# A change to a kernel

A Trainium2 kernel in Tile. Each change is traced through the code before it is run; then its result is given, and at the end why.

## The inputs

From the reference program:

~~~python
D_MODEL = 1024
BATCH = 1
SEQ = 512
DEPTH = 1
CTX_LEN = 256
GRID_W = 64
EPS = 1e-6
MIX_WIDTH = D_MODEL
GLA_WIDTH = MIX_WIDTH // 2
DIFF_WIDTH = MIX_WIDTH - GLA_WIDTH
GLA_HEADS = 4
GLA_DV = GLA_WIDTH // GLA_HEADS
GLA_DK = GLA_DV // 2
GLA_QK = GLA_HEADS * GLA_DK
GLA_GATE_RANK = 16
GLA_GATE_NORM = 16.0
GLA_CHUNK = 64
DIFF_HEADS = 4
DIFF_DV = DIFF_WIDTH // DIFF_HEADS
DIFF_DH = DIFF_DV // 2
ROPE_BASE = 10000.0
ROPE_AXIS_DIM = DIFF_DH // 2
Q_BLOCK = 128
FFN_HIDDEN = ((8 * D_MODEL // 3 + 255) // 256) * 256
IN_SIZES = (GLA_QK, GLA_QK, GLA_WIDTH, GLA_WIDTH, 2 * GLA_GATE_RANK, DIFF_WIDTH, DIFF_WIDTH, DIFF_WIDTH)
W_IN_COLS = sum(IN_SIZES)
CHUNK = 64
D_FF = 2816
A_HEADS = 8
A_HEAD_DIM = 64
A_Q_W = A_HEADS * A_HEAD_DIM
IDX_HEADS = 8
IDX_DIM = 64
TOPK_MAX = 256
B_HEADS = 8
QK_NOPE = 64
QK_ROPE = 32
V_DIM = 64
Q_LORA = 384
KV_LORA = 256
B_V_W = B_HEADS * V_DIM
ROPE_THETA = 10000.0
NUM_BUCKETS = 32
MAX_DISTANCE = 128
IN_COLS = sum(IN_SIZES_2)
def setup_inputs(seed=0):
    out = dict(first_inputs(seed))
    for name, value in second_inputs(seed + 1).items():
        if name != "x":
            out[name + "_2"] = value
    return out
def setup_inputs(seed=0):
    import zlib
    import numpy as np
    out = dict(_drawn_inputs(seed))
    spreads = {}
    factors = {'b_mod': 3.929,
     'norm1_g': 8.0,
     'gla_gate_bias': 8.0,
     'gla_norm_g': 8.0,
     'diff_q_norm_g': 8.0,
     'diff_k_norm_g': 8.0,
     'diff_lambda_q': 8.0,
     'diff_lambda_k': 8.0,
     'diff_norm_g': 36.022,
     'norm2_g': 8.0,
     'b_ada_2': 4.072,
     'g_ffn1_2': 8.0,
     'g_mix_2': 7.828,
     'g_cq_2': 8.0,
     'w_uq_2': 3.414,
     'g_ckv_2': 8.0,
     'w_uk_2': 3.861,
     'rel_bias_2': 20.722,
     'g_ffn2_2': 7.447}
    for name, (base, spread) in spreads.items():
        noise = np.random.default_rng([zlib.crc32(name.encode()), seed]).standard_normal(out[name].shape)
        drawn = base * np.exp(spread * noise) if base else spread * noise
        out[name] = __import__('jax').numpy.asarray(drawn.astype(out[name].dtype))
    for name, factor in factors.items():
        out[name] = (out[name] * factor).astype(out[name].dtype)
    return out
~~~

## The kernel

This version passes the check below. Parts that the changes do not touch are left out, as marked.

~~~python
from contextlib import ExitStack
from itertools import islice
import numpy as np
import concourse.bass as bass
import concourse.tile as tile
from concourse import mybir
from concourse._compat import with_exitstack
F32 = mybir.dt.float32
F32R = mybir.dt.float32r
BF16 = mybir.dt.bfloat16
I32 = mybir.dt.int32
U8 = mybir.dt.uint8
AF = mybir.ActivationFunctionType
ALU = mybir.AluOpType
AX = mybir.AxisListType
NT = 512
NCX = 256
KD = 8
EPS = 1e-6
BIG = 1.0e30
TAKEN = -3.0e38
LEVELS = (64, 32, 16, 8, 4, 2, 1)
GROUPS = ((0, 5), (5, 5), (10, 5), (15, 7))
NHID = 22
NA, NE, ND = 14, 4, 20
PG, PB, PC = 2, 4, 2
def _bucket_steps():
    n_at = list(range(0, 8)) + [8, 12, 16, 23, 32, 46, 64, 91]
    order, steps = [15], [-float(1 << 30)]
    for b in range(14, -1, -1):
        order.append(b)
        steps.append(-(n_at[b + 1] - 1.0))
    for b in range(1, 16):
        order.append(16 + b)
        steps.append(float(n_at[b]))
    return order, steps
def _constants():
    p = np.arange(128)
    cols = {}
    cols["ident"] = np.eye(128)
    perm = np.zeros((128, 128))
    perm[p, p ^ 16] = 1.0
    cols["perm"] = perm
    cols["dmask"] = (np.arange(32)[None, :] == (p % 32)[:, None]) * 1.0
    t = np.arange(NT)
    row, col = (t // 64).astype(np.float32), (t % 64).astype(np.float32)
    inv = (np.float32(10000.0) ** (-np.arange(16, dtype=np.float32) / np.float32(16))).astype(np.float32)
    f = np.arange(64)
    ang = (np.where((f // 32)[None, :] == 0, row[:, None], col[:, None]) * inv[f % 16][None, :]).astype(np.float32)
    sgn = np.where((f // 16) % 2 == 1, 1.0, -1.0)[None, :]
    tok = lambda a: a.reshape(4, 128, 64).transpose(1, 0, 2).reshape(128, 256)
    cols["cos"] = tok(np.cos(ang.astype(np.float64)))
    cols["sin"] = tok(np.sin(ang.astype(np.float64)) * sgn)
# ... lines 54 to 72 left out
    cols["chunkkey"] = ck
    return {k: np.ascontiguousarray(v, np.float32) for k, v in cols.items()}
_CONST_A = ("ident", "perm", "dmask", "freq", "steps", "q4mask")
def _feat(v):
    v = np.asarray(v)
    v = v.reshape(v.shape[:-1] + (v.shape[-1] // 128, 128))
    return np.moveaxis(v, -1, 0)
def _rows(w, kt):
    w = np.asarray(w)
    m = w.shape[1] // 128
    return np.ascontiguousarray(w.reshape(kt, 128, m, 128).transpose(2, 1, 0, 3)).reshape(m, 128, kt * 128)
def _modw(w):
    w = np.asarray(w)
    n = w.shape[1] // 1024
    return np.ascontiguousarray(w.reshape(8, 128, n, 8, 4, 32).transpose(2, 0, 1, 4, 3, 5)).reshape(n, 8, 128, 1024)
_SMALLS = (
    ("norm1_g", 8), ("norm2_g", 8), ("g_ffn1", 8), ("g_mix", 8), ("g_ffn2", 8), ("g_final", 8),
    ("b_mod", 48), ("b_ada", 72), ("gate_bias", 4), ("gla_norm", 1),
    ("diff_norm", 1), ("rb", 8), ("rb_prev", 8),
)
def pack(inp):
    g = {k: np.asarray(v) for k, v in inp.items()}
    out = {}
    out["xT"] = np.ascontiguousarray(g["x"][0].reshape(NT, 8, 128).transpose(2, 1, 0))
    out["ctxT"] = np.ascontiguousarray(g["ctx"][0].reshape(NCX, 8, 128).transpose(2, 1, 0))
    sm = {}
    out["c3"] = np.stack([_feat(g["c"][0]), _feat(g["c_ctx"]), _feat(g["c_2"][0])], axis=1).reshape(128, 24)
    for a, b in (("norm1_g", "norm1_g"), ("norm2_g", "norm2_g"), ("g_ffn1", "g_ffn1_2"), ("g_mix", "g_mix_2"),
                 ("g_ffn2", "g_ffn2_2"), ("b_mod", "b_mod"), ("b_ada", "b_ada_2")):
        sm[a] = _feat(g[b][0])
    out["g_lat"] = np.ascontiguousarray(np.broadcast_to(np.concatenate([g["g_cq_2"][0], g["g_ckv_2"][0]])[None], (128, 640)))
    sm["g_final"] = _feat(g["g_final_2"])
    sm["gate_bias"] = _feat(g["gla_gate_bias"][0].reshape(-1))
    sm["gla_norm"] = _feat(g["gla_norm_g"][0])
    swap = np.arange(64) ^ 16
    gq_, gk_ = g["diff_q_norm_g"][0], g["diff_k_norm_g"][0]
    lq, lk = (g[n][0].reshape(128) for n in ("diff_lambda_q", "diff_lambda_k"))
    out["diff_rows"] = np.ascontiguousarray(np.broadcast_to(np.concatenate([gq_, gq_[swap], gk_, gk_[swap], lq, lk])[None], (128, 512)))
    sm["diff_norm"] = _feat(g["diff_norm_g"][0])
    order, _ = _bucket_steps()
    rb = np.zeros((32, 8), np.float32)
    rp = np.zeros((32, 8), np.float32)
    for t in range(31):
        rb[t] = g["rel_bias_2"][order[t]]
        if t:
            rp[t] = g["rel_bias_2"][order[t - 1]]
    sm["rb"] = np.tile(rb, (4, 1))
    sm["rb_prev"] = np.tile(rp, (4, 1))
    out["smalls"] = np.ascontiguousarray(np.concatenate([sm[n].reshape(128, w) for n, w in _SMALLS], axis=1))
    cst = _constants()
    out["const_a"] = np.ascontiguousarray(np.concatenate([cst[n] for n in _CONST_A], axis=1))
    out["const_rope"] = np.ascontiguousarray(np.concatenate([cst["cos"], cst["sin"]], axis=1))
    out["const_gla"] = np.ascontiguousarray(np.concatenate([cst["levels"]], axis=1))
    out["const_seg"] = cst["seg"]
    out["const_chunk"] = np.ascontiguousarray(np.concatenate([cst["chunkrow"], cst["chunkkey"]], axis=1))
    out["pos"] = g["positions_2"].reshape(1, NT)
    out["w_mod"] = _modw(g["w_mod"][0][:, 2048:])
    w = g["w_mod"][0][:, :2048].reshape(8, 128, 2, 2, 512)
    out["w_mod0"] = np.ascontiguousarray(w.transpose(3, 0, 1, 2, 4)).reshape(2, 8, 128, 1024)
    out["w_ada"] = _modw(g["w_ada_2"][0])
    w = g["w_in"][0]
    gq, gk, gv, gr, gd, dq, dk, dv = np.split(w, np.cumsum([256, 256, 512, 512, 32, 512, 512])[:7], axis=1)
    out["w_fm"] = _rows(np.concatenate([gk, gq, gr], axis=1), 8)
    out["w_gd"] = np.ascontiguousarray(np.tile(gd.reshape(8, 128, 32).transpose(1, 0, 2), (1, 1, 4))).reshape(128, 1024)
    def tokw(v, per):
        kt, n = v.shape[0] // 128, v.shape[1]
        return np.ascontiguousarray(v.reshape(kt // per, per, 128, n).transpose(0, 2, 1, 3)).reshape(kt // per, 128, per * n)
    for nm, v in (("gv", gv), ("dq", dq), ("dk", dk), ("dv", dv)):
        out["w_" + nm] = tokw(v, 2)
    gu = np.zeros((2, 16, 2, 2, 128), np.float32)
    up = g["gla_gate_up"][0].reshape(2, 16, 2, 128)
    for z in range(2):
        gu[z, :, z] = up[z]
    out["gate_up"] = np.ascontiguousarray(gu.reshape(32, 4, 128).transpose(1, 0, 2)).reshape(128, 128)
    out["w_out"] = _rows(g["w_out"][0], 8)
    def ffn(a, b, name):
        t = _rows(a, 8)
        out[name + "_in"] = np.ascontiguousarray(t.reshape(2, NHID, 128, 1024).transpose(1, 2, 0, 3)).reshape(NHID, 128, 2048)
        for i, (k0, n) in enumerate(GROUPS):
            out[f"{name}_out{i}"] = _rows(b[k0 * 128:(k0 + n) * 128], n)
    ffn(g["w_ffn_in"][0], g["w_ffn_out"][0], "f0")
    ffn(g["w_ffn1_in_2"][0], g["w_ffn1_down_2"][0], "f1")
    ffn(g["w_ffn2_in_2"][0], g["w_ffn2_down_2"][0], "f2")
# ... lines 156 to 160 left out
    out["w_ckv"] = tokw(ckv, 4)
    uq = g["w_uq_2"][0].reshape(384, 8, 96)
    out["w_uq"] = _rows(np.concatenate([uq[:, :, 64:].reshape(384, 256), uq[:, :, :64].reshape(384, 512)], axis=1), 3)
    out["w_uk"] = _rows(g["w_uk_2"][0], 2)
    out["w_uv"] = tokw(g["w_uv_2"][0], 2)
# ... lines 166 to 170 left out
def kernel_body(ctx: ExitStack, tc: tile.TileContext, A: dict, out: bass.AP, dbg=None):
    nc = tc.nc
    V, SC, PE, GP = nc.vector, nc.scalar, nc.tensor, nc.gpsimd
    const = ctx.enter_context(tc.tile_pool(name="const", bufs=1))
    sp = ctx.enter_context(tc.tile_pool(name="s", bufs=1))
    sq_p = ctx.enter_context(tc.tile_pool(name="sq", bufs=5))
    wr = ctx.enter_context(tc.tile_pool(name="wr", bufs=3))
    wh = ctx.enter_context(tc.tile_pool(name="wh", bufs=8))
    wl = ctx.enter_context(tc.tile_pool(name="wl", bufs=8))
    dram = ctx.enter_context(tc.tile_pool(name="dram", bufs=1, space=bass.MemoryType.DRAM))
    tiny = ctx.enter_context(tc.tile_pool(name="tiny", bufs=10))
    ps_p = ctx.enter_context(tc.tile_pool(name="ps", bufs=1, space=bass.MemoryType.PSUM))
    def S(name, dt=F32):
        return sp.tile([128, 1024], dt, tag="a", name=name, bufs=NA)
    def E(name, dt=F32):
        return sp.tile([128, 1024], dt, tag="e", name=name, bufs=NE)
    def D(name, dt=F32):
        return sp.tile([128, 1024], dt, tag="d", name=name, bufs=ND)
    def SQ(name):
        return sq_p.tile([128, 256], F32, tag="sq", name=name)
    def T(name, n=4, dt=F32):
        t = tiny.tile([128, 16], dt, tag="t", name=name)
        return t[:, :n]
    def M(name, n=8):
        t = tiny.tile([128, 16], F32, tag="m", name=name, bufs=8)
        return t[:, :n]
    def G(name="g"):
        return ps_p.tile([128, 512], F32, tag="g", name=name, bufs=PG)
    def B(name="a"):
        return ps_p.tile([128, 512], F32, tag="b", name=name, bufs=PB)
    def C(name="c"):
        return ps_p.tile([128, 512], F32, tag="c", name=name, bufs=PC)
    def see(name, ap):
        if dbg is not None and name in dbg:
            nc.sync.dma_start(out=dbg[name], in_=ap)
    c3 = const.tile([128, 24], F32, name="c3")
    nc.sync.dma_start(out=c3, in_=A["c3"])
    widths = {"ident": 128, "perm": 128, "dmask": 32, "freq": 16, "steps": 1, "q4mask": 32}
    ca = const.tile([128, sum(widths.values())], F32, name="ca")
    nc.sync.dma_start(out=ca, in_=A["const_a"])
    cs, o = {}, 0
    for n in _CONST_A:
        cs[n] = ca[:, o:o + widths[n]]
        o += widths[n]
    ident = cs["ident"]
    smalls = const.tile([128, sum(w for _, w in _SMALLS)], F32, name="smalls")
    sm, o = {}, 0
    for n, w in _SMALLS:
        sm[n] = smalls[:, o:o + w]
        o += w
    xs = []
    def x_tiles(src, queue):
        xs[:] = [D(f"x{i}") for i in range(4)]
        for i in range(4):
            queue.dma_start(out=xs[i], in_=src[:, 2 * i:2 * i + 2, :])
    def xk(k):
        return xs[k // 2][:, (k % 2) * 512:(k % 2) * 512 + 512]
    nc.sync.dma_start(out=smalls, in_=A["smalls"])
    x_tiles(A["xT"], nc.sync)
    cT = [S(f"cT{i}") for i in range(2)]
    for i in range(2):
        nc.sync.dma_start(out=cT[i], in_=A["ctxT"][:, 4 * i:4 * i + 4, :])
    wm = {}
    def load_mod0(hq):
        for k in range(KD):
            wm[hq, k] = S("wm")
            nc.sync.dma_start(out=wm[hq, k], in_=A["w_mod0"][hq, k])
    load_mod0(0)
    ones = const.tile([128, 128], F32, name="ones")
    V.memset(ones, 1.0)
    csil = const.tile([128, 24], F32, name="csil")
    SC.activation(csil, c3, AF.Silu)
    modx = const.tile([128, 48], F32, name="modx")
    modc = const.tile([128, 16], F32, name="modc")
    mod2 = const.tile([128, 72], F32, name="mod2")
    def mod_raw(src):
        raw = wr.tile([128, 1024], F32, tag="raw", name="raw")
        nc.sync.dma_start(out=raw, in_=src)
        return raw
    def mod_close(ps, dst, bias):
        t = SQ("modt")
        q8 = lambda a: a.rearrange("p (q r) -> p q r", r=32)
        V.tensor_tensor(q8(t), q8(ps), cs["dmask"].unsqueeze(1).to_broadcast([128, 8, 32]), op=ALU.mult)
        r = T("modr", 8)
        V.tensor_reduce(r, q8(t), axis=AX.X, op=ALU.add)
        V.tensor_tensor(dst, r, bias, op=ALU.add)
    def mod_mm(p, lhsT, src, first, last):
        for g in range(4):
            PE.matmul(p[32 * g:32 * g + 32, :256], lhsT=lhsT, rhs=src[:, 256 * g:256 * g + 256],
                      start=first, stop=last, tile_position=(0, 32 * g))
    def mod_vec(src, ci, dst, bias, pool=False, late=0):
        acc = D("macc")
        for k in range(KD):
            raw = mod_raw(src[k])
            c = csil[:, ci * 8 + k:ci * 8 + k + 1]
            if pool:
                SC.activation(raw if k else acc, raw, AF.Copy, scale=c)
# ... lines 268 to 280 left out
        def __init__(self, tiles, width):
            self.tiles, self.width = tiles, width
        def __getitem__(self, key):
            i = key[1].start // self.width
            o = i * self.width
            return self.tiles[i][:, key[1].start - o:key[1].stop - o]
    def split_w(raw, n, eng=None):
        hi = wh.tile([128, 512], F32R, tag="hi", name="hi")
        lo = wl.tile([128, 512], F32R, tag="lo", name="lo")
        SC.copy(hi[:, :n], raw)
        (eng or V).tensor_tensor(lo[:, :n], raw, hi[:, :n].bitcast(F32), op=ALU.subtract)
        return hi, lo
    def load_raw(src, n):
        raw = wr.tile([128, 1024], F32, tag="raw", name="raw")
        nc.sync.dma_start(out=raw[:, :n], in_=src)
        return raw
    def load_w(src, n, eng=None, width=512, raw=None):
        raw = load_raw(src, n) if raw is None else raw
        ts = [split_w(raw[:, o:min(o + width, n)], min(width, n - o), eng) for o in range(0, n, width)]
        return tuple(Pieces(t, width) for t in zip(*ts))
    def mm3(ps, whi, wlo, xh, xl, first, last):
        PE.matmul(ps, lhsT=whi, rhs=xh, start=first, stop=False)
        PE.matmul(ps, lhsT=whi, rhs=xl, start=False, stop=False)
        PE.matmul(ps, lhsT=wlo, rhs=xh, start=False, stop=last)
    def mul(w, kt, ps, f, ks=None):
        hi, lo = w
        for k in ks or range(kt):
            c = slice(k * 128, k * 128 + 128)
            xh, xl = f(k)
            mm3(ps, hi[:, c], lo[:, c], xh, xl, k == 0, k == kt - 1)
    def half(f, hf):
        return lambda k: tuple(a[:, hf * 256:hf * 256 + 256] for a in f(k))
    def proj(src, kt, jobs, eng=None):
        w = load_w(src, kt * 128, eng)
        for ps, f in jobs:
            mul(w, kt, ps, f)
    def proj_halves(srcs, kt, outs, f):
        ws = [load_w(s, kt * 128) for s in srcs]
        for hf in range(2):
            for k in range(kt):
                c = slice(k * 128, k * 128 + 128)
                xh, xl = f(hf)(k)
                for (hi, lo), ps in zip(ws, outs):
                    mm3(ps[:, hf * 256:hf * 256 + 256], hi[:, c], lo[:, c], xh, xl, k == 0, k == kt - 1)
    lates = []
    def proj_tok(src, kt, per, n, toks, raw=None):
        us = [load_w(src[u], per * n, GP if u == 3 else None, 512, None if u else raw) for u in range(kt // per)]
        for f, evac in toks:
            ps = G("ptok")
            for k in range(kt):
                xh, xl = f(k)
                hi, lo = us[k // per]
                c = slice((k % per) * n, (k % per) * n + n)
                PE.matmul(ps[:, :n], lhsT=xh, rhs=hi[:, c], start=k == 0, stop=False)
                PE.matmul(ps[:, :n], lhsT=xh, rhs=lo[:, c], start=False, stop=False)
# ... lines 336 to 342 left out
    def emit(*gens):
        for g in gens:
            for _ in g:
                pass
    def chain(*gens):
        for g in gens:
            yield from g
    def step(g, n):
        for _ in islice(g, n):
            pass
    def pipeline(units, fill=None, n=0):
        live, units = [], iter(units)
# ... lines 355 to 366 left out
    def split(dst_hi, dst_lo, src):
        SC.copy(dst_hi, src)
        V.tensor_tensor(dst_lo, src, dst_hi.bitcast(F32), op=ALU.subtract)
    def rsq_cols(s, n, inv):
        h, y, t = T("rsh", n), T("rsy", n), T("rst", n)
        V.tensor_scalar(h, s, 0.5 * inv, 0.5 * EPS, op0=ALU.mult, op1=ALU.add)
        V.tensor_scalar(y.bitcast(I32), h.bitcast(I32), -0.5, 1593268703.0 - 2147483648.0, op0=ALU.mult, op1=ALU.add)
        for _ in range(3):
            for i in range(n):
                c = slice(i, i + 1)
                V.scalar_tensor_tensor(t[:, c], y[:, c], h[:, c], y[:, c], op0=ALU.mult, op1=ALU.mult)
            V.scalar_tensor_tensor(y, t, 1.5, y, op0=ALU.subtract, op1=ALU.mult)
        return y
    def rsq(v, n):
        y, t = T("rsy", n), T("rst", n)
        V.tensor_scalar(y.bitcast(I32), v.bitcast(I32), -0.5, 1597463007.0, op0=ALU.mult, op1=ALU.add)
        for _ in range(3):
            V.scalar_tensor_tensor(t, y, -0.5, y, op0=ALU.mult, op1=ALU.mult)
            V.tensor_tensor(t, t, v, op=ALU.mult)
            V.scalar_tensor_tensor(y, t, 1.5, y, op0=ALU.add, op1=ALU.mult)
        return y
    def add_square(acc, hf, k):
        t = SQ("nsq") if k else acc
        SC.activation(t, xh_(hf)(k), AF.Square)
        if k:
            V.tensor_tensor(acc, acc, t, op=ALU.add)
    def norm_factor(acc):
        ps = C("nps")
        for t in range(2):
            PE.matmul(ps[:, t:t + 1], lhsT=acc[:, t * 128:t * 128 + 128], rhs=ones[:, 0:1], start=True, stop=True)
        y = rsq_cols(ps[:, 0:2], 2, 1.0 / 1024)
        dg = SQ("ndg")
        V.tensor_tensor(dg.rearrange("p (t i) -> p t i", t=2), ident.unsqueeze(1).to_broadcast([128, 2, 128]),
                        y.unsqueeze(2).to_broadcast([128, 2, 128]), op=ALU.mult)
        pr = C("nbc")
        PE.matmul(pr[:, :256], lhsT=ones, rhs=dg, start=True, stop=True)
        return pr[:, :256]
    def modulated(ks, src, r, gs, sh, dst):
        for k in ks:
            hi, lo, *t = dst(k)
            t = t[0] if t else SQ("mt")
            V.scalar_tensor_tensor(t, src(k), gs[:, k:k + 1], r, op0=ALU.mult, op1=ALU.mult)
            SC.activation(hi, t, AF.Identity, bias=sh[:, k:k + 1])
            V.scalar_tensor_tensor(lo, t, sh[:, k:k + 1], hi.bitcast(F32), op0=ALU.add, op1=ALU.subtract)
    def gains(g, scale, name):
        t = const.tile([128, 8], F32, name=name)
        V.scalar_tensor_tensor(t, scale, 1.0, g, op0=ALU.add, op1=ALU.mult)
        return t
    def pair(t):
        return t[:, 0:512], t[:, 512:1024]
    def xh_(hf):
        return lambda k: xk(k)[:, hf * 256:hf * 256 + 256]
    def norm_x(g, scale, sh, name):
        h, gs = [], []
        def go(hf, acc):
            if not h:
                gs.append(gains(g, scale, name))
                h.extend(D(f"h{k}", F32R) for k in range(KD))
            r = norm_factor(acc)
            modulated(range(KD), xh_(hf), r, gs[0], sh, half(lambda k: pair(h[k]), hf))
        return (lambda k: pair(h[k])), go
    def add_out(ps, m, gate, hf=None):
        x = xk(m) if hf is None else xh_(hf)(m)
        V.scalar_tensor_tensor(x, ps, gate[:, m:m + 1], x, op0=ALU.mult, op1=ALU.add)
    def out_gemm(srcs, kt, f2, gate, after, halves=False, fill=0, last=None):
        if not halves:
            ms = range(4 if after is not None else KD)
            two = [(load_w(srcs[m], kt * 128), G("dn")) for m in range(2)]
            for ks in (range(kt - 1), range(kt - 1, kt)):
                for w, ps in two:
                    mul(w, kt, ps, f2(None), ks)
            for m in ms:
                if m < 2:
# ... lines 440 to 471 left out
    def by_half(f):
        return lambda hf: f if hf is None else half(f, hf)
    background = []
    def bg():
        while background:
            try:
                next(background[0])
                return
            except StopIteration:
                background.pop(0)
    def norm_f(g, scale, sh, name):
        N, tt, misc_ = {}, {}, []
        def go(hf, acc):
            if not misc_:
                misc_.append(gains(g, scale, name))
                dsh = const.tile([128, 4], F32, name=name + "d")
                V.tensor_tensor(dsh, sh[:, 4:8], sh[:, 0:4], op=ALU.subtract)
                misc_.append(dsh)
            for kh in range(2):
                tt[kh, hf] = S(f"tt{kh}{hf}")
                N[kh, hf] = [D(f"hq{kh}{hf}", F32R) for _ in range(2)]
            r = norm_factor(acc)
            def dst(k):
                c = slice((k % 4) * 256, (k % 4) * 256 + 256)
                hi, lo = N[k // 4, hf]
                return hi[:, c], lo[:, c], tt[k // 4, hf][:, c]
            modulated(range(KD), xh_(hf), r, misc_[0], sh, dst)
        def combine():
            dsh = misc_[1]
            c = lambda j: slice(j * 256, j * 256 + 256)
            t11, t12, t21, t22 = tt[0, 0], tt[0, 1], tt[1, 0], tt[1, 1]
            def done(key, t, eng):
                hi, lo = N[key] = [S("hs", F32R) for _ in range(2)]
                SC.copy(hi, t)
                eng.tensor_tensor(lo, t, hi.bitcast(F32), op=ALU.subtract)
# ... lines 507 to 517 left out
        def f(hf):
            def at_(k):
                c = slice((k % 4) * 256, (k % 4) * 256 + 256)
                return tuple(a[:, c] for a in N[k // 4, hf])
            return at_
        return (N, f, combine), go
    def ffn(name, h, gate, after, fill=1, before=None):
        N, f, combine = h
        src = lambda i, x: A[name + "_in"][i][:, x * 1024:x * 1024 + 1024]
        def prep(i):
            a, b, n = S("wga"), S("wup"), S("wsum")
            nc.sync.dma_start(out=b, in_=src(i, 1))
            nc.sync.dma_start(out=a, in_=src(i, 0))
            q0, q1 = slice(0, 512), slice(512, 1024)
            GP.tensor_tensor(n[:, q0], b[:, q0], b[:, q1], op=ALU.add)
            GP.tensor_tensor(n[:, q1], n[:, q0], a[:, q0], op=ALU.subtract)
# ... lines 534 to 540 left out
        def part(ps, w, key):
            (hi, lo), (xh, xl) = w, N[key]
            for k in range(4):
                cw, cx = slice(k * 128, k * 128 + 128), slice(k * 256, k * 256 + 256)
                mm3(ps, hi[:, cw], lo[:, cw], xh[:, cx], xl[:, cx], k == 0, k == 3)
        def seven(w):
            X, Y, W, Z = G("p15"), B("p24"), G("p63"), B("p7")
# ... lines 548 to 569 left out
        def close(u, g_, up):
            V.tensor_tensor(u[:, 0:512], g_, up, op=ALU.mult)
            hd = D("hid", F32R)
            SC.copy(hd[:, 0:512], u[:, 0:512])
            GP.tensor_tensor(hd[:, 512:1024], u[:, 0:512], hd[:, 0:512].bitcast(F32), op=ALU.subtract)
            return hd
# ... lines 576 to 598 left out
    gs_c = const.tile([128, 8], F32, name="gs_c")
    gs_1 = const.tile([128, 8], F32, name="gs_1")
# ... lines 601 to 603 left out
    def hc_k(k):
        b = (k % 2) * 512
        return hcp[k // 2][:, b:b + 256], hcp[k // 2][:, b + 256:b + 512]
    def squares(ts, width, names):
        a = names[0]
        for i, t in enumerate(ts):
            d = names[i] if i < len(names) else names[1 + (i - 1) % (len(names) - 1)]
            SC.activation(d, t, AF.Square)
            if i:
                V.tensor_tensor(a, a, d, op=ALU.add)
        w = 512
        while w >= width:
            V.tensor_tensor(a[:, 0:w], a[:, 0:w], a[:, w:2 * w], op=ALU.add)
            w //= 2
        return a
    def rms(a, n, bank):
        ps = G("nps")
        for t in range(n):
            PE.matmul(ps[:, t:t + 1], lhsT=a[:, t * 128:t * 128 + 128], rhs=ones[:, 0:1], start=True, stop=True)
        y = rsq_cols(ps[:, 0:n], n, 1.0 / 1024)
        dg = S("ndg")[:, 0:n * 128]
        V.tensor_tensor(dg.rearrange("p (t i) -> p t i", t=n), ident.unsqueeze(1).to_broadcast([128, n, 128]),
                        y.unsqueeze(2).to_broadcast([128, n, 128]), op=ALU.mult)
        pr = bank("nbc")[:, 0:n * 128]
        PE.matmul(pr, lhsT=ones, rhs=dg, start=True, stop=True)
        return pr
    pr = rms(squares(xs, 512, [E("sq0") for _ in range(4)]), 4, C)
    prc = rms(squares(cT, 256, [S("sqc") for _ in range(2)]), 2, C)
    for t in xs:
        q = t.rearrange("p (k i) -> p k i", i=512)
        V.tensor_tensor(q, q, pr.unsqueeze(1).to_broadcast([128, 2, 512]), op=ALU.mult)
    rc = SQ("rc")
    SC.copy(rc, prc)
    for t in cT:
        q = t.rearrange("p (k i) -> p k i", i=256)
        GP.tensor_tensor(q, q, rc.unsqueeze(1).to_broadcast([128, 4, 256]), op=ALU.mult)
    first_w = []
    for src in (A["w_gd"], A["w_fm"][0], A["w_fm"][1]):
        first_w.append(E("fw"))
        nc.sync.dma_start(out=first_w[-1], in_=src)
    load_mod0(1)
    first_w = [load_w(None, 1024, e, raw=raw) for e, raw in zip((GP, V, GP), first_w)]
    fx = [B() for _ in range(3)]
    fc = [C() for _ in range(2)]
    jobs = [(0, fx[0], hx_k), (0, fc[0][:, :NCX], hc_k), (1, fx[1], hx_k), (1, fc[1][:, :NCX], hc_k), (2, fx[2], hx_k)]
    def first_products(ks, js):
        for m, ps, f in js:
            mul(first_w[m], KD, ps, f, ks)
    def mod0(hq):
        pm = G("modp")
        for k in range(KD):
            for g in range(4):
                PE.matmul(pm[32 * g:32 * g + 2, 0:256], lhsT=csil[:, k:16:8], rhs=wm[hq, k][:, g * 256:g * 256 + 256],
                          start=k == 0, stop=k == KD - 1, tile_position=(0, 32 * g))
        return pm
    pm = mod0(0)
    for hq in range(2):
        row = S("mrow")
        for g in range(4):
            (SC.copy if g % 2 else V.tensor_copy)(row[0:2, g * 256:g * 256 + 256], pm[32 * g:32 * g + 2, 0:256])
        if hq:
            gq_w = [wr.tile([128, 1024], F32, tag="raw", name="raw") for _ in range(3)]
            for t, src in zip(gq_w, (A["w_fm"][2], A["w_fm"][3], A["w_gv"][0])):
                V.tensor_copy(t[0:1, 0:1], row[0:1, 0:1])
                nc.sync.dma_start(out=t, in_=src)
        pt = G("mrT")
        for i in range(8):
            PE.transpose(pt[:, 2 * i:2 * i + 2], row[0:2, i * 128:i * 128 + 128], ident[0:2, 0:2])
        q4 = slice(hq * 4, hq * 4 + 4)
        v2 = lambda t: t.rearrange("p (v q) -> p v q", q=8)[:, :, q4]
        p4 = pt[:, 0:16].rearrange("p (v q c) -> p c v q", v=2, c=2)
        for ci, m, gs in ((0, modx[:, 0:16], gs_1), (1, modc, gs_c)):
            V.tensor_tensor(v2(m[:, 0:16]), p4[:, ci], v2(sm["b_mod"][:, 0:16]), op=ALU.add)
            V.scalar_tensor_tensor(gs[:, q4], m[:, 8 + hq * 4:12 + hq * 4], 1.0, sm["norm1_g"][:, q4], op0=ALU.add, op1=ALU.mult)
        ks = range(hq * 4, hq * 4 + 4)
        for k in ks:
            for j, (t, gs, m, (hi, lo)) in enumerate(((xk(k), gs_1, modx, hx_k(k)),
                                                      (cT[k // 4][:, (k % 4) * 256:(k % 4) * 256 + 256], gs_c, modc, hc_k(k)))):
                if (k + j) % 2:
                    SC.activation(t, t, AF.Identity, scale=gs[:, k:k + 1], bias=m[:, k:k + 1])
                else:
                    V.tensor_scalar(t, t, gs[:, k:k + 1], m[:, k:k + 1], op0=ALU.mult, op1=ALU.add)
                split(hi, lo, t)
        if hq == 0:
            first_products(ks, jobs[:3])
            pm = mod0(1)
            first_products(ks, jobs[3:])
        else:
            first_products(ks, jobs)
    gup = S("gup")[:, 0:128]
    nc.scalar.dma_start(out=gup, in_=A["gate_up"])
    c4 = lambda t: t.rearrange("p (c i) -> p c i", i=128)
    gdn = S("gdn")
    SC.copy(gdn[:, 0:512], fx[0])
    SC.copy(gdn[:, 512:768], fc[0][:, :NCX])
    seg = S("seg")
    nc.scalar.dma_start(out=seg[:, 0:512], in_=A["const_seg"])
    V.memset(seg[:, 512:768], 1.0)
    nbias = const.tile([128, 4], F32, name="nbias")
    V.tensor_scalar(nbias, sm["gate_bias"], -1.0, None, op0=ALU.mult)
    ga = [S(f"ga{i}") for i in range(3)]
    gu = [S(f"gu{i}") for i in range(3)]
    for n, a in ((512, 0), (256, 512)):
        pss = [B("gt") for _ in range(4)]
        for zi, ps in enumerate(pss):
            r = slice(32 * zi, 32 * zi + 32)
            PE.matmul(ps[:, :n], lhsT=gup[r], rhs=gdn[r, a:a + n], start=True, stop=True, tile_position=(32 * zi, 0))
        for zi, ps in enumerate(pss):
            ti, c0 = (2, zi * 256) if a else (zi // 2, (zi % 2) * 512)
            SC.activation(gu[ti][:, c0:c0 + n], ps[:, :n], AF.Identity, scale=-1.0, bias=nbias[:, zi:zi + 1])
    for t, u in zip(ga, gu):
        V.tensor_scalar(t, u, 30.0, None, op0=ALU.min)
    for t in ga:
# ... lines 717 to 720 left out
        V.tensor_tensor(u, u, t, op=ALU.max)
    cf, eb, cec = S("cf"), S("eb"), S("cec")
    tb = const.tile([128, 8], F32, name="tb")
    for p in range(2):
        c = slice(p * 512, p * 512 + 512)
        V.tensor_tensor_scan(cf[:, c], seg[:, 0:512], gu[0][:, c], 0.0, op0=ALU.mult, op1=ALU.add)
        V.tensor_tensor_scan(eb[:, c], seg[:, 0:512], gu[1][:, c], 0.0, op0=ALU.mult, op1=ALU.add)
        for z in range(2):
            c = slice(z * 512 + p * 256, z * 512 + p * 256 + 256)
            V.tensor_tensor_scan(cec[:, c], seg[:, 512:768], gu[2][:, c], 0.0, op0=ALU.mult, op1=ALU.add)
    V.tensor_copy(tb, c4(eb)[:, :, 127])
    V.tensor_tensor(eb, eb, gu[1], op=ALU.subtract)
# ... lines 733 to 745 left out
    def tok_k(t):
        if t < 2:
            return lambda k: tuple(a[:, t * 128:t * 128 + 128] for a in hc_k(k))
        return lambda k: tuple(a[:, (t - 2) * 128:(t - 2) * 128 + 128] for a in hx_k(k))
    def tok_store(dst):
        def put(t):
            return lambda ps: SC.copy(dst[t // 2][:, (t % 2) * 512:(t % 2) * 512 + 512], ps)
        return [(tok_k(t), put(t)) for t in range(6)]
# ... lines 754 to 757 left out
    dec = const.tile([128, 16], F32, name="dec")
# ... lines 759 to 761 left out
    def state(srcs, prev, a, dst):
# ... lines 763 to 765 left out
        for k_ap, _ in srcs:
            for p in range(2):
                PE.transpose(ps[:, i * 128:i * 128 + 128], k_ap(p), ident)
                i += 1
        SC.copy(kk[:, :i * 128], ps[:, :i * 128])
# ... lines 771 to 775 left out
        for p in range(2):
            for e in range(2):
                r = slice(64 * e, 64 * e + 64)
                s_ap = ps[r, p * 256 + e * 128:p * 256 + e * 128 + 128]
                d_ap = dst[r, p * 128:p * 128 + 128]
# ... lines 781 to 784 left out
    def states():
# ... lines 786 to 788 left out
        for p in range(2):
            c = slice(p * 256, p * 256 + 256)
            V.tensor_scalar(w[:, c], cec[:, c], -1.0, cec[:, p * 256 + 255:p * 256 + 256], op0=ALU.mult, op1=ALU.add)
        SC.activation(w[:, 0:512], w[:, 0:512], AF.Exp, scale=-1.0 / 16)
        SC.activation(w[:, 512:1024], cec[:, 512:1024], AF.Exp, scale=-1.0 / 16)
        for z in range(2):
            c = slice(z * 512, z * 512 + 512)
            V.tensor_tensor(w[:, c], gkc[:, 0:512], w[:, c], op=ALU.mult)
        for z in range(2):
# ... lines 798 to 802 left out
        V.tensor_tensor(c4(kx[0]), cl_b, c4(cf), op=ALU.subtract)
# ... lines 804 to 815 left out
    lev = const.tile([128, 896], U8, name="lev")
# ... lines 817 to 819 left out
    at = [S(f"at{i}") for i in range(2)]
    def block(e, cp, i):
        j, p = divmod(i, 2)
        ch = 2 * cp + j
        return slice(64 * e, 64 * e + 64), slice(p * 512 + ch * 128, p * 512 + ch * 128 + 128), (p, ch)
    def level(li, h):
        if h:
# ... lines 827 to 858 left out
    def levels():
        for li, h in enumerate(LEVELS + (0,)):
            level(li, h)
            yield
# ... lines 863 to 866 left out
        V.tensor_tensor(qf, qf, gq, op=ALU.mult)
        V.tensor_tensor(c4(qb), tb_b, c4(eb), op=ALU.subtract)
        SC.activation(qb, qb, AF.Exp, scale=-1.0 / 16)
        V.tensor_tensor(qb, qb, gq, op=ALU.mult)
# ... lines 871 to 894 left out
    dng = const.tile([128, 2], F32, name="dng")
    V.tensor_scalar(dng[:, 0:1], sm["diff_norm"], 0.8, None, op0=ALU.mult)
    V.tensor_scalar(dng[:, 1:2], sm["gla_norm"], 0.5, None, op0=ALU.mult)
    rope0, rope = S("rope0"), S("rope")
    nc.scalar.dma_start(out=rope0[:, 0:512], in_=A["const_rope"])
    nc.scalar.dma_start(out=rope0[:, 512:1024], in_=A["diff_rows"])
    gqk, lamq, lamk = rope0[:, 512:768], rope0[:, 768:896], rope0[:, 896:1024]
    lam = const.tile([128, 4], F32, name="lam")
# ... lines 903 to 940 left out
    def flip(a):
        pt = B("dnT")
        for hd in range(4):
            PE.transpose(pt[:, hd * 128:hd * 128 + 128], a[:, hd * 128:hd * 128 + 128], ident)
        return pt
    rows = lambda c: (slice(64 * c, 64 * c + 64), slice(64 - 64 * c, 128 - 64 * c))
    K2 = [{}, {}]
    def put_k(t):
        def go(ps):
            a = normed(ps, 1, t, 1.0)
            def late():
                pt = flip(a)
                i = 2 if t < 2 else (t - 2) // 2
                for c in range(2):
                    r = rows(c)[0]
                    if t % 2 == 0:
                        K2[c][i] = D(f"k2{c}{i}", F32R)
                    d = K2[c][i].rearrange("p (h k) -> p h k", h=4)[:, :, (t % 2) * 128:(t % 2) * 128 + 128]
                    SC.copy(d[0:64], c4(pt[r]))
                    V.tensor_tensor(d[64:128], c4(pt[r]), d[0:64].bitcast(F32), op=ALU.subtract)
# ... lines 961 to 963 left out
    def put_q(t):
        def go(ps):
            if t % 2 == 0:
                qn.append(D("qn"))
            normed(ps, 0, t, 0.125, qn_t(t - 2))
        return go
    def stack_q(qt):
        pt = flip(qn_t(qt))
        Q = [S(f"q2{c}", F32R) for c in range(2)]
        for c in range(2):
            r = rows(c)[0]
            SC.copy(Q[c][0:64, 0:512], pt[r])
            SC.copy(Q[c][64:128, 0:512], pt[r])
            V.tensor_tensor(Q[c][0:64, 512:1024], pt[r], Q[c][0:64, 0:512].bitcast(F32), op=ALU.subtract)
        return Q
# ... lines 979 to 982 left out
    def gr_proj():
        gr.extend(S(f"gr{i}") for i in range(2))
        for m in range(4):
            ps = G()
            proj(A["w_fm"][4 + m], KD, [(ps, hx_k)], GP)
            SC.copy(gr[m // 2][:, (m % 2) * 512:(m % 2) * 512 + 512], ps)
            yield
    def mod_1(v, pool=False):
        return mod_vec(A["w_mod"][v], 0, modx[:, 16 + 8 * v:24 + 8 * v], sm["b_mod"][:, 16 + 8 * v:24 + 8 * v], pool, 1)
    mods = chain(*(mod_1(v, True) for v in range(4)))
    fill = chain(proj_tok(A["w_gv"], KD, 2, 512, tok_store(gv), gq_w[2]), proj_tok(A["w_dv"], KD, 2, 512, tok_store(dv)))
# ... lines 994 to 1009 left out
    def tile_of(ts, q, x):
        if x not in ts[q // 2]:
            ts[q // 2][x] = D("mx", F32R)
        return ts[q // 2][x].rearrange("p (h i) -> p h i", h=4)[:, :, (q % 2) * 128:(q % 2) * 128 + 128]
    Qs, po_, fac_ = {}, {}, {}
    def unit(qt, hd):
        if hd == 0:
            if qt == 0:
                Qs[0] = stack_q(0)
            fac_[qt] = tiny.tile([128, 16], F32, tag="f", name="dfac", bufs=2)
# ... lines 1020 to 1023 left out
        for c in range(2):
            for i in range(3):
                d = sx[c][:, i * 256:i * 256 + 256] if i < 2 else sc[:, c * 256:c * 256 + 256]
                for x, r in enumerate((slice(0, 128), slice(0, 64))):
                    PE.matmul(d, lhsT=Q2[c][r, x * 512 + hd * 128:x * 512 + hd * 128 + 128],
                              rhs=K2[c][i][r, hd * 256:hd * 256 + 256], start=x == 0, stop=x == 1)
# ... lines 1030 to 1076 left out
        pt = G("doT")
        for hd in range(4):
            PE.transpose(pt[:, hd * 128:hd * 128 + 128], od[:, hd * 128:hd * 128 + 128], ident)
        SC.activation(tile_of(dmx, qt, 0), c4(pt), AF.Copy, scale=dng[:, 0:1])
# ... lines 1081 to 1100 left out
    def mk(hf):
        def f(k):
            ts = gmx if k < 4 else dmx
            return tuple(ts[hf][x][:, (k % 4) * 256:(k % 4) * 256 + 256] for x in range(2))
        return f
    hpi = const.tile([128, 1], F32, name="hpi")
    crow = const.tile([128, 192], BF16, name="crow")
    first = const.tile([128, 2], F32, name="first")
    dl = const.tile([128, 8], F32, name="dl")
    co = const.tile([128, 3, 32], BF16, name="co")
# ... lines 1111 to 1193 left out
    gt1, gt2, gt3 = (const.tile([128, 8], F32, name=f"hg{i}") for i in range(3))
    V.tensor_scalar(gt1, mod2[:, 16:24], 0.5, None, op0=ALU.mult)
    h2_k, go = norm_x(sm["g_mix"], mod2[:, 32:40], mod2[:, 24:32], "gs_4")
    def keep():
        for n, cols in (("rot2", ((0, 1024),)), ("rel", ((128, 256), (512, 1024)))):
            t = S(n)
            for a, b in cols:
                nc.scalar.dma_start(out=t[:, a:b], in_=tabs[n][:, a:b])
            tabs[n] = t
# ... lines 1203 to 1205 left out
    spill = dram.tile([128, KD, NT], F32, name="spill")
    for i in range(4):
        nc.scalar.dma_start(out=spill[:, 2 * i:2 * i + 2, :], in_=xs[i])
    def stack(ps, scale, hi_ap, lo_ap):
        SC.activation(hi_ap, ps, AF.Copy, scale=scale)
        V.scalar_tensor_tensor(lo_ap, ps, scale, hi_ap.bitcast(F32), op0=ALU.mult, op1=ALU.subtract)
# ... lines 1212 to 1227 left out
    pt = C("mT")
# ... lines 1229 to 1232 left out
    wi = const.tile([128, 32], F32, name="wi")
# ... lines 1234 to 1273 left out
    def rotate(src, rws, dst):
        ps = C("rt")
        PE.matmul(ps, lhsT=cs["perm"], rhs=src, start=True, stop=True)
        t = E("rtt")
        V.tensor_tensor(t[rws, 0:512], ps[rws], rot2[rws, 512:1024], op=ALU.mult)
        V.tensor_tensor(t[rws, 512:1024], src[rws], rot2[rws, 0:512], op=ALU.mult)
        V.tensor_tensor(dst, t[rws, 0:512], t[rws, 512:1024], op=ALU.add)
# ... lines 1281 to 1316 left out
    def lat_proj(src, kt, f2):
        w = load_w(src, kt * 128)
        ps = G("lp")
        for hf in range(2):
            mul(w, kt, ps[:, hf * 256:hf * 256 + 256], f2(hf))
        return ps
# ... lines 1323 to 1347 left out
        kp = E("kp")
# ... lines 1349 to 1376 left out
    def gates():
        for m in range(KD):
            sigs[m] = S("sig")
            for z in range(2):
                ps = G("gl")
                proj(A["w2"][11 + 8 * z + m], KD, [(ps, h2_k)], GP if m < 4 else None)
                SC.activation(sigs[m][:, z * 512:z * 512 + 512], ps, AF.Tanh, scale=0.5)
                yield
# ... lines 1385 to 1390 left out
    def softmax(ps, e, pool):
        mx = M("mx")
        V.tensor_reduce(mx[:, 0:1], ps, axis=AX.X, op=ALU.max, negate=True)
        SC.activation(e, ps, AF.Exp, bias=mx[:, 0:1], accum_out=mx[:, 2:3])
        V.reciprocal(mx[:, 3:4], mx[:, 2:3])
        if pool:
            GP.tensor_tensor(e, e, mx[:, 3:4].to_broadcast([128, e.shape[1]]), op=ALU.mult)
        else:
            V.tensor_scalar(e, e, mx[:, 3:4], None, op0=ALU.mult)
# ... lines 1400 to 1433 left out
    def mix_fill():
        some = islice(gate, 6)
        for i in range(19):
            step(pick, 2)
            if i % 3 == 2:
                step(some, 1)
            yield
# ... lines 1441 to 1495 left out
    def spread(n, gap):
        for i in range(99):
            if i % gap == 0 and i // gap < n:
                step(gate, 1)
            yield
# ... lines 1501 to 1537 left out
def kernel(**inputs):
    import concourse.bacc as bacc
    from concourse.bass_utils import run_bass_kernel_spmd
    arrays = {f"in_{k}_dram": v for k, v in pack(inputs).items()}
    nc = bacc.Bacc("TRN2", target_bir_lowering=False, num_devices=1)
    aps = {k[3:-5]: nc.dram_tensor(k, v.shape, mybir.dt.from_np(v.dtype), kind="ExternalInput").ap() for k, v in arrays.items()}
    out = nc.dram_tensor("out_0_dram", (KD, 128, NT), F32, kind="ExternalOutput").ap()
    with tile.TileContext(nc) as tc:
        kernel_body(tc, aps, out)
    r = run_bass_kernel_spmd(nc, [arrays], core_ids=[0])
    y = r.results[0]["out_0_dram"]
    return np.ascontiguousarray(y.reshape(1, KD * 128, NT).transpose(0, 2, 1))
~~~

## The check

Each version is built for the chip and then run in the instruction-level simulator with its race detector on. The run must end, and the outputs must be finite and agree with the reference within bounds. A version can fail by a data race, a semaphore race, a deadlock, NaN or inf, wrong values, a read of memory that it has not written, or a refusal by the build. The simulator fills memory that was never written with NaN and refuses most reads of bytes that still belong to an earlier tile. Tile gives a tile its slot at its first write; tiles of one tag take their slots in the order in which the code first writes them, while other ready work may be reordered; a deadlock over slots is found when the kernel is built.

## Change 1, to the kernel above

~~~diff
--- before.py
+++ after.py
@@ -127,8 +127,8 @@
     out["const_chunk"] = np.ascontiguousarray(np.concatenate([cst["chunkrow"], cst["chunkkey"]], axis=1))
     out["pos"] = g["positions_2"].reshape(1, NT)
     out["w_mod"] = _modw(g["w_mod"][0][:, 2048:])
-    w = g["w_mod"][0][:, :2048].reshape(8, 128, 2, 2, 512)
-    out["w_mod0"] = np.ascontiguousarray(w.transpose(3, 0, 1, 2, 4)).reshape(2, 8, 128, 1024)
+    w = g["w_mod"][0][:, :2048].reshape(4, 2, 128, 2, 4, 256)
+    out["w_mod0"] = np.ascontiguousarray(w.transpose(4, 0, 2, 1, 3, 5)).reshape(4, 4, 128, 1024)
     out["w_ada"] = _modw(g["w_ada_2"][0])
     w = g["w_in"][0]
     gq, gk, gv, gr, gd, dq, dk, dv = np.split(w, np.cumsum([256, 256, 512, 512, 32, 512, 512])[:7], axis=1)
@@ -231,10 +231,10 @@
     for i in range(2):
         nc.sync.dma_start(out=cT[i], in_=A["ctxT"][:, 4 * i:4 * i + 4, :])
     wm = {}
-    def load_mod0(hq):
-        for k in range(KD):
-            wm[hq, k] = S("wm")
-            nc.sync.dma_start(out=wm[hq, k], in_=A["w_mod0"][hq, k])
+    def load_mod0(q):
+        for kp in range(4):
+            wm[q, kp] = S("wm")
+            nc.sync.dma_start(out=wm[q, kp], in_=A["w_mod0"][q, kp])
     load_mod0(0)
     ones = const.tile([128, 128], F32, name="ones")
     V.memset(ones, 1.0)
@@ -641,7 +641,8 @@
     for src in (A["w_gd"], A["w_fm"][0], A["w_fm"][1]):
         first_w.append(E("fw"))
         nc.sync.dma_start(out=first_w[-1], in_=src)
-    load_mod0(1)
+    for q in range(1, 4):
+        load_mod0(q)
     first_w = [load_w(None, 1024, e, raw=raw) for e, raw in zip((GP, V, GP), first_w)]
     fx = [B() for _ in range(3)]
     fc = [C() for _ in range(2)]
@@ -649,33 +650,36 @@
     def first_products(ks, js):
         for m, ps, f in js:
             mul(first_w[m], KD, ps, f, ks)
-    def mod0(hq):
+    def mod0(q):
         pm = G("modp")
-        for k in range(KD):
+        for kp in range(4):
             for g in range(4):
-                PE.matmul(pm[32 * g:32 * g + 2, 0:256], lhsT=csil[:, k:16:8], rhs=wm[hq, k][:, g * 256:g * 256 + 256],
-                          start=k == 0, stop=k == KD - 1, tile_position=(0, 32 * g))
+                k = 2 * kp + g // 2
+                PE.matmul(pm[32 * g:32 * g + 2, 0:256], lhsT=csil[:, k:16:8], rhs=wm[q, kp][:, g * 256:g * 256 + 256],
+                          start=kp == 0, stop=kp == 3, tile_position=(0, 32 * g))
         return pm
     pm = mod0(0)
-    for hq in range(2):
+    for q in range(4):
         row = S("mrow")
         for g in range(4):
             (SC.copy if g % 2 else V.tensor_copy)(row[0:2, g * 256:g * 256 + 256], pm[32 * g:32 * g + 2, 0:256])
-        if hq:
+        if q == 3:
             gq_w = [wr.tile([128, 1024], F32, tag="raw", name="raw") for _ in range(3)]
             for t, src in zip(gq_w, (A["w_fm"][2], A["w_fm"][3], A["w_gv"][0])):
                 V.tensor_copy(t[0:1, 0:1], row[0:1, 0:1])
                 nc.sync.dma_start(out=t, in_=src)
         pt = G("mrT")
-        for i in range(8):
-            PE.transpose(pt[:, 2 * i:2 * i + 2], row[0:2, i * 128:i * 128 + 128], ident[0:2, 0:2])
-        q4 = slice(hq * 4, hq * 4 + 4)
-        v2 = lambda t: t.rearrange("p (v q) -> p v q", q=8)[:, :, q4]
-        p4 = pt[:, 0:16].rearrange("p (v q c) -> p c v q", v=2, c=2)
+        for i in range(4):
+            for par in range(2):
+                PE.matmul(pt[:, 2 * i:2 * i + 2], lhsT=row[0:2, par * 512 + i * 128:par * 512 + i * 128 + 128],
+                          rhs=ident[0:2, 0:2], start=par == 0, stop=par == 1)
+        q2 = slice(q * 2, q * 2 + 2)
+        v2 = lambda t: t.rearrange("p (v q) -> p v q", q=8)[:, :, q2]
+        p4 = pt[:, 0:8].rearrange("p (v q c) -> p c v q", v=2, c=2)
         for ci, m, gs in ((0, modx[:, 0:16], gs_1), (1, modc, gs_c)):
             V.tensor_tensor(v2(m[:, 0:16]), p4[:, ci], v2(sm["b_mod"][:, 0:16]), op=ALU.add)
-            V.scalar_tensor_tensor(gs[:, q4], m[:, 8 + hq * 4:12 + hq * 4], 1.0, sm["norm1_g"][:, q4], op0=ALU.add, op1=ALU.mult)
-        ks = range(hq * 4, hq * 4 + 4)
+            V.scalar_tensor_tensor(gs[:, q2], m[:, 8 + q * 2:10 + q * 2], 1.0, sm["norm1_g"][:, q2], op0=ALU.add, op1=ALU.mult)
+        ks = range(q * 2, q * 2 + 2)
         for k in ks:
             for j, (t, gs, m, (hi, lo)) in enumerate(((xk(k), gs_1, modx, hx_k(k)),
                                                       (cT[k // 4][:, (k % 4) * 256:(k % 4) * 256 + 256], gs_c, modc, hc_k(k)))):
@@ -684,12 +688,10 @@
                 else:
                     V.tensor_scalar(t, t, gs[:, k:k + 1], m[:, k:k + 1], op0=ALU.mult, op1=ALU.add)
                 split(hi, lo, t)
-        if hq == 0:
-            first_products(ks, jobs[:3])
-            pm = mod0(1)
-            first_products(ks, jobs[3:])
-        else:
-            first_products(ks, jobs)
+        first_products(ks, jobs[:3])
+        if q < 3:
+            pm = mod0(q + 1)
+        first_products(ks, jobs[3:])
     gup = S("gup")[:, 0:128]
     nc.scalar.dma_start(out=gup, in_=A["gate_up"])
     c4 = lambda t: t.rearrange("p (c i) -> p c i", i=128)
~~~

### Trace

1. The diff, hunk by hunk.
- `pack`: `out["w_mod0"]` changes from (2, 8, 128, 1024) to (4, 4, 128, 1024).
- `load_mod0(q)`: four `S("wm")` tiles per call instead of eight. They use tag "a", bufs `NA`.
- The call `load_mod0(1)` becomes calls for q = 1, 2, 3, all placed before the `first_w` split.
- `mod0(q)`: one `G("modp")` bank, 16 matmuls over four quadrants, with k = 2·kp + g//2.
- The loop runs four trips: `mrow` (tag "a"), `mrT` (tag "g"), `gq_w` at q == 3, four pairs of accumulating matmuls instead of eight transposes, and `q2` indexing.
- Tail: `first_products(ks, jobs[:3])`, then `mod0(q + 1)` while q < 3, then `jobs[3:]`.

2. Is the packing consistent with its reader? `reshape(4, 2, 128, 2, 4, 256)` has axes kp, parity, p, v, q, c. Row = kp·256 + par·128 + p, and column = v·1024 + q·256 + c. The transpose `(4, 0, 2, 1, 3, 5)` gives q, kp, p, par, v, c, so the free offset is par·512 + v·256 + c, and g = offset//256 = 2·par + v. The matmul uses `k = 2 * kp + g // 2` = 2·kp + par, which matches row block k. For kp=0, g=0: k=0. For kp=3, g=3: k=7. `csil[:, k:16:8]` picks k and k+8, two columns for two output rows. The index arithmetic is correct.

3. Does accumulation in `pm` hold? Each g writes `pm[32 * g:32 * g + 2, 0:256]`, one quadrant each, with `start=kp == 0`. The Trainium skill's page on PSUM says `first_mm` clears the bits of the bank only on the quadrants written, so four open groups in four quadrants are independent. Each sums four products, giving even k for g = 0, 1 and odd k for g = 2, 3.

4. Do the new matmuls into `pt` add the two halves and transpose them? lhsT is `row[0:2, par * 512 + i * 128 : ...+128]`, K=2 and M=128; rhs is `ident[0:2, 0:2]`, N=2. The output [128, 2] at columns 2i..2i+1 is row[c, i·128+p] plus row[c, 512+i·128+p]. The groups are not interleaved: par 0 starts and par 1 stops before i+1 starts, whose bit clearing leaves finished data in place. `p4 = pt[:, 0:8]` splits as v=2, q=2, c=2, and column 2i+c with i = 2v+qq agrees. All eight columns are written before they are read. `v2` gives [128, 2, 2] on both sides, and `8 + q * 2:10 + q * 2` picks the scale columns. For q=3 these are 14:16.

5. Do the products still accumulate over all k? `ks` is range(0,2), (2,4), (4,6), (6,8). `mul` starts at k == 0 and stops at k == 7, per job. `fx` takes three of PB = 4 banks and `fc` two of PC = 2. The sums are complete at q=3.

6. Slots of tag "a", `NA` = 14, in code order of first write: cT0, cT1 (2), wm[0,0..3] (4), `ndg` of the first `rms` (1), `sqc` (2), `ndg` of the second `rms` (1). Lines 601 to 603 are left out; anything they took would only add. That is 10. Next come wm[1,·], wm[2,·], wm[3,·], 12 tiles, then `mrow` of trip 0. wm[1] takes the four unused slots. `ndg`, the two `sqc` and the second `ndg` die with the `rms` products, so wm[2] gets four. wm[0] dies with `mod0(0)`, so wm[3] gets those four.

7. What is live when `S("mrow")` of trip 0 is first written? cT holds 2, because `cT[k // 4]` is read for k up to 7: cT[0] through trip 1, cT[1] through trip 3. wm[1], wm[2], wm[3] hold 12. That is 14 of 14. `mrow` of trip 0 comes after all of them in the tag's order, so it needs one of these released.

8. Which release can come? cT[0] needs trip 1, so it is later than `mrow` of trip 0. wm[1] is read only by `mod0(1)`, wm[2] by `mod0(2)`, wm[3] by `mod0(3)`. Can `mod0(1)` run early, being independent of `mrow`'s values? Its matmuls write `pm = G("modp")`, tag "g", PG = 2. First writes in that tag run: `modp` 0, `mrT` 0, `modp` 1. So `modp` 1 must follow the first write of `mrT` 0, which is the matmul with `lhsT=row[0:2, ...]`, and so needs `mrow` 0 written.

9. The cycle is closed: `mrow` 0 waits for a wm[1] slot; wm[1] waits for `mod0(1)`; `modp` 1 waits for `mrT` 0; `mrT` 0 waits for `mrow` 0. Does the original count avoid this? There, 2 cT + 8 wm[1] = 10 were live at `mrow` 0, so slots were free and that version agrees with the constant 14.

10. Remaining places. `gq_w` takes three `raw` slots, with the V copy from `row` then the DMA, now at q == 3; each write has its source. `first_w` uses the `E` tag unchanged. Operand types are F32 on both sides of the new matmul, and TensorE writes PSUM and reads SBUF only. Nothing else shows a fault.

11. Weighing: the numerics of the split into even and odd k hold throughout. The slot cycle does not depend on timing, since the 14 live tiles and the order inside tags "a" and "g" are fixed by the code. It should be met while the kernel is built, before any value is computed. The forecast is a deadlock over slots at `S("mrow")` of the first trip.

Verdict before the run: it deadlocks (chance of passing: 4 in 100).

### Result

The version deadlocked.

~~~text
DeadlockException: Deadlock detected!
Tile mrow_281 (needed by I-282, InstTensorCopy from kernel.py::665) is waiting for a slot of tag 'a' of pool 's' (bufs=14); all of that tag's slots are held by cT0_95, cT1_96, wm_211, wm_213, wm_215, wm_217, wm_219, wm_221, wm_223, wm_225, wm_227, wm_229, wm_231, wm_233.
If the tiles on a line above must be live at the same time, raise bufs= for their tag or give some of them another tag.
  line 1547, in kernel: with tile.TileContext(nc) as tc:
~~~

## Trying a fix

Step 9 of the trace found this cycle. `mrow_281` is trip 0's row, and the 14 holders are `cT0_95`, `cT1_96` and the twelve tiles `wm_211` to `wm_233` of step 7. The repair must postpone `load_mod0(3)` until `mod0(1)` has read `wm[1]`.

~~~diff
--- before.py
+++ after.py
@@ -642,5 +642,5 @@
         first_w.append(E("fw"))
         nc.sync.dma_start(out=first_w[-1], in_=src)
-    for q in range(1, 4):
+    for q in range(1, 3):
         load_mod0(q)
     first_w = [load_w(None, 1024, e, raw=raw) for e, raw in zip((GP, V, GP), first_w)]
@@ -692,4 +692,6 @@
         if q < 3:
             pm = mod0(q + 1)
+            if q == 0:
+                load_mod0(3)
         first_products(ks, jobs[3:])
     gup = S("gup")[:, 0:128]
~~~

At trip 0 tag "a" holds two `cT` and eight `wm` tiles, so `mrow` is the eleventh of 14. `mod0(1)` then frees four slots before the last four loads, and `mod0(3)` runs two trips later. The `gq_w` transfers still follow in program order. The risks are tiles in left-out lines 601 to 603 and a fault in the new `mrT` sums that the build error hid; the packing and the PSUM groups recount correctly. Chance of passing: 88 in 100.

The patched version passed the check.

The run confirms that the order of loads now fits the slots and that the new packing and `mrT` sums pass; the patched version was not run on a chip. It cures the fault for the check and gives up issuing the last group's loads before the loop. "The repair must postpone `load_mod0(3)` until `mod0(1)` has read `wm[1]`" is too strong: another tag for `mrow` would also break the cycle, though untried.

## Why change 1 failed

The deciding rule is one of the build: a tile takes its slot at its first write, and within a tag first writes keep code order. The second tag closes the circle too, because in its order `modp` 1 must follow the first write of `mrT` 0, which reads `row`. Before the change, 2 `cT` and 8 `wm` tiles preceded the first `mrow`, which left four of the 14 slots. Those had last been held by `wm[0]` tiles, and `mod0(0)`, whose sums `mrow` copies anyway, releases them without waiting for `mrow`.

On a chip. The build stops while the instructions are being ordered, so no program exists and nothing reaches a chip.

The trace in hindsight. The forecast of a deadlock was right, and steps 6 to 9 decided it. Step 6 left open what lines 601 to 603 might take; the holders show that nothing from them held a slot of tag "a" at that moment. Step 9 rested on the tag order; in that order `modp` 1 is also a third tile for the two `PG` slots, so it needs `modp` 0 or `mrT` 0 released, and both releases wait on `row`. The numerics of steps 2 to 5 were not run in the failing version; the patched version keeps those lines and passes.

To carry over. When loads are hoisted ahead of a loop, count the tiles of their tag still live at the loop's first write in that tag. If the count equals `bufs`, check whether every reader that would free a slot has to wait for that write.
